# A change to a kernel

A Trainium2 kernel in raw Bass. Each change is traced through the code before it is run; then its result is given, and at the end why.

## The inputs

From the reference program:

~~~python
D_MODEL = 2048
BATCH = 1
SEQ = 128
DEPTH = 1
DEC_BATCH = 1
DEC_SEQ = 256
PAST_LEN = 128
GRID_W = 64
HEAD_DIM = 128
D_MIX = D_MODEL
D_ATTN = D_MIX // 2
D_CONV = D_MIX - D_ATTN
N_HEADS = D_ATTN // HEAD_DIM
N_KV_HEADS = 2
GQA_GROUP = N_HEADS // N_KV_HEADS
D_KV = N_KV_HEADS * HEAD_DIM
CONV_WIDTH = 3
N_EXPERTS = 16
EC_CAPACITY_FACTOR = 2
D_FF_EXPERT = D_MODEL // 2
Q_BLOCK = 128
ROPE_THETA = 10000.0
RMS_EPS = 1e-6
D_IN_PROJ = D_ATTN + 2 * D_KV + 3 * D_CONV
N_MOD = 6
kernel_name = "hybrid_attn_shortconv_ec_moe_dit_step"
_drawn_inputs = setup_inputs
def setup_inputs(seed: int = 0) -> dict:
    key = jax.random.key(seed)
    ks = jax.random.split(key, 24)
    f32 = jnp.float32
    nrm = lambda k, shape, s: jax.random.normal(k, shape, f32) * s
    d_in_s = D_MODEL ** -0.5
    return {
        "x_prompt": nrm(ks[0], (BATCH, SEQ, D_MODEL), 1.0),
        "x_sample": nrm(ks[1], (DEC_BATCH, DEC_SEQ, D_MODEL), 1.0),
        "cache_k": nrm(ks[2], (DEC_BATCH, DEPTH, PAST_LEN, N_KV_HEADS, HEAD_DIM), 1.0),
        "cache_v": nrm(ks[3], (DEC_BATCH, DEPTH, PAST_LEN, N_KV_HEADS, HEAD_DIM), 1.0),
        "c": nrm(ks[4], (DEC_BATCH, D_MODEL), 1.0),
        "c_ctx": nrm(ks[5], (D_MODEL,), 1.0),
        "w_ada": nrm(ks[6], (DEPTH, D_MODEL, N_MOD * D_MODEL), 0.5 * d_in_s),
        "b_ada": nrm(ks[7], (DEPTH, N_MOD * D_MODEL), 0.02),
        "g_norm1": 1.0 + nrm(ks[8], (DEPTH, D_MODEL), 0.02),
        "w_in": nrm(ks[9], (DEPTH, D_MODEL, D_IN_PROJ), d_in_s),
        "g_q": 1.0 + nrm(ks[10], (DEPTH, HEAD_DIM), 0.02),
        "g_k": 1.0 + nrm(ks[11], (DEPTH, HEAD_DIM), 0.02),
        "conv_w": nrm(ks[12], (DEPTH, CONV_WIDTH, D_CONV), CONV_WIDTH ** -0.5),
        "g_attn_out": 1.0 + nrm(ks[13], (DEPTH, D_ATTN), 0.02),
        "g_conv_out": 1.0 + nrm(ks[14], (DEPTH, D_CONV), 0.02),
        "w_out": nrm(ks[15], (DEPTH, D_MIX, D_MODEL), D_MIX ** -0.5),
        "g_norm2": 1.0 + nrm(ks[16], (DEPTH, D_MODEL), 0.02),
        "w_router": nrm(ks[17], (DEPTH, D_MODEL, N_EXPERTS), d_in_s),
        "w_gate": nrm(ks[18], (DEPTH, N_EXPERTS, D_MODEL, D_FF_EXPERT), d_in_s),
        "w_up": nrm(ks[19], (DEPTH, N_EXPERTS, D_MODEL, D_FF_EXPERT), d_in_s),
        "w_down": nrm(ks[20], (DEPTH, N_EXPERTS, D_FF_EXPERT, D_MODEL), D_FF_EXPERT ** -0.5),
    }
def setup_inputs(seed=0):
    import zlib
    import numpy as np
    out = dict(_drawn_inputs(seed))
    spreads = {}
    factors = {'g_norm1': 2.997, 'g_q': 8.0, 'g_attn_out': 8.0, 'g_conv_out': 8.0, 'g_norm2': 8.0}
    for name, (base, spread) in spreads.items():
        noise = np.random.default_rng([zlib.crc32(name.encode()), seed]).standard_normal(out[name].shape)
        drawn = base * np.exp(spread * noise) if base else spread * noise
        out[name] = __import__('jax').numpy.asarray(drawn.astype(out[name].dtype))
    for name, factor in factors.items():
        out[name] = (out[name] * factor).astype(out[name].dtype)
    return out
~~~

## The kernel

This version passes the check below. Parts that the changes do not touch are left out, as marked.

~~~python
from contextlib import ExitStack
import numpy as np
import concourse.bass as bass
from concourse import mybir
F32 = mybir.dt.float32
F32R = mybir.dt.float32r
ALU = mybir.AluOpType
ACT = mybir.ActivationFunctionType
AX_X = mybir.AxisListType.X
P = 128
D = 2048
KC = D // P
# ... lines 13 to 18 left out
D_ATTN = NH * HD
D_CONV = D - D_ATTN
AC = D_ATTN // P
CCH = D_CONV // P
D_KV = NKV * HD
N_MOD = 6
NE = 16
FF = D // 2
FC = FF // P
CAP_CTX, CAP_LAT = 2 * T_CTX // NE, 2 * T_LAT // NE
CAP = CAP_CTX + CAP_LAT
PAIRS = NE // 2
ES = 64
PW = 2 * ES
assert CAP <= ES
GRID_W = 64
EPS = 1e-6
SCALE = HD ** -0.5
SLOT = 4096
BLK = 512
UC = 256
UNIT = 8 * UC
RAW = 3
PARTS = 2
# ... lines 43 to 56 stand in the diff
ADDED = range(HERE, KC)
# ... lines 58 to 64 stand in the diff
SPARED = [35, 36]
PIECES = [(0, (k,)) for k in range(KC)] + [(1, (k,)) for k in range(KC)] + [(2, (2 * n, 2 * n + 1)) for n in range(KC // 2)]
PIECE_ENDS = [KC, 2 * KC, 2 * KC + KC // 2]
PIECE_SEM = [k % A_BUFS for k in range(KC)] + [k % B_BUFS for k in range(KC)] + 2 * [7, 8, 0, 1]
PIECE_FREE = [max(k - A_BUFS + 1, 0) for k in range(KC)] + [9, 10, 11, 12, 13, 14, 15, 16, 16] + [KC + k - B_BUFS + 1 for k in range(B_BUFS, KC)] + \
    [24, 25, 26, 28] + [33, 34, 35, 0]
START_LOADS = [*range(12), "u0", *range(12, 19), "u1", *range(19, 24), "u2", *range(24, 28), "u3", *range(28, 34), "u4", 34, 35, "u5", 36, 37, "u6", 38, 39, "u7"]
PIECES_AT = {(0, 2): [16, 17], (1, 2): [18, 19, 20], (2, 2): [21, 22], (3, 2): [23, 24, 25], (4, 2): [26, 27, 28, 29], (5, 0): [30, 31],
             (6, 2): [32, 33], (7, 2): [34], (9, 2): [37], (10, 2): [38, 39]}
TURN_AT = {(5, 1, 0): 1, (11, 0, 1): 2}
U_Q = 8
IDLE_FROM, IDLE_PIECE, IDLE_H = 8, 5, 12
ATT = 2
CTX_UNITS = NH // 2
ATT_UNITS = CTX_UNITS + NH
ATT_END = ATT + 6 + ATT_UNITS - 1
C_ID, C_ROPE, C_IOTA = 0, P, P + 256
C_OFF = C_IOTA + ES
C_ALL = C_OFF + 1
V_C, V_CTX, V_G1, V_G2, V_GA, V_GC, V_TAP = 0, 16, 32, 48, 64, 72, 80
V_ALL = V_TAP + 3 * CCH
MATS = [("g", 0), ("u", 0), ("g", 1), ("d", 0), ("u", 1), ("d", 1)]
PER_PAIR = 2 * len(MATS)
RING = 8
# ... lines 89 to 106 left out
def build(nc, x_prompt, x_sample, cache_k, cache_v, c, c_ctx, w_ada, b_ada, g_norm1, w_in, g_q, g_k, conv_w,
          g_attn_out, g_conv_out, w_out, g_norm2, w_router, w_gate, w_up, w_down, consts,
          y_prompt, y_sample, state_k, state_v):
    with ExitStack() as ctx:
        def sb(name, shape):
            return ctx.enter_context(nc.sbuf_tensor(name, shape, F32))
        def sem(name):
            return ctx.enter_context(nc.semaphore(name))
# ... lines 115 to 181 left out
        piece_bufs = [[ring[:, 4 + n // 2, n % 2 * D:n % 2 * D + 2 * BLOCKS[0][1]] for n in range(A_BUFS)],
                      [late[:, 0:b_width], hid[:, 0:b_width], hid[:, b_width:2 * b_width], *in_parts, ring[:, 7, 0:b_width], ring[:, 7, D:D + b_width]],
                      [ring[:, 7, 0:c_size], ring[:, 7, D:D + c_size], late[:, 0:c_size], hid[:, 0:c_size]]]
# ... lines 185 to 189 left out
        spared_sums = [hid[:, 2 * D // 2:3 * D // 2], hid[:, 3 * D // 2:4 * D // 2]]
        ada_buf = [ring[:, 7, 0:D], ring[:, 7, D:2 * D]]
        added_up = [ring[:, 6, 0:D], ring[:, 6, D:2 * D]]
        added_up_3 = [res[:, 0:D], res[:, D:2 * D]]
        early_up = [res[:, D:2 * D], res[:, 2 * D:3 * D]]
        chunk_3 = res[:, 2 * D:3 * D]
        x_copy = nc.dram_tensor("x_copy", (X_PARTS, P, X_PART), F32).ap()
# ... lines 197 to 202 left out
        cond = early[:, 0:32 * KC].rearrange("p (k n) -> p k n", k=KC)
# ... lines 204 to 235 left out
        g2_slots = res[:, KC * PW:KC * PW + D]
# ... lines 237 to 240 left out
        def row_block(tile, c):
            o = c % 2 * 2 * BLK + c // 2 * BLK
            return tile[:, o:o + BLK]
        rt = hid[:, rt_at:rt_at + 4 * BANK]
        lg_parts = rt[:, 0:T]
        RT = 64
        aff2 = rt[:, T:T + 2 * RT].rearrange("p (h e) -> p h e", h=2)
        work, mask, rank = (rt[0:RT, T + 2 * RT + n * T_LAT:T + 2 * RT + (n + 1) * T_LAT] for n in range(3))
        small_at = T + 2 * RT + 3 * T_LAT
        lg = rt[:, small_at:small_at + NT * NE].rearrange("p (n e) -> p n e", n=NT)
        r_small = rt[:, small_at + 64:small_at + 80]
        top8 = rt[0:RT, small_at + 96:small_at + 104]
        rstd2 = stat[:, 20:20 + NT]
        psum = ctx.enter_context(nc.psum_tensor("psum", [P, 8, BANK], F32))
        bank = [psum[:, i, :] for i in range(8)]
        ident_in, small_in, cache_in, wr_in = sem("ident_in"), sem("small_in"), sem("cache_in"), sem("wr_in")
        x_in = [sem(f"x_in{n}") for n in range(NT)]
        piece_in = [sem(f"piece_in{n}") for n in range(B_BUFS)]
        w_used, spared_added = sem("w_used"), sem("spared_added")
        start_rows_out, start_turned = sem("start_rows_out"), sem("start_turned")
        raw_landed = [sem(f"raw_landed{n}") for n in range(RAW)]
        hi_ready, lo_ready, unit_used = sem("hi_ready"), sem("lo_ready"), sem("unit_used")
        h_hi, h_parts_ready = sem("h_hi"), sem("h_parts_ready")
        normed, mix_hi = sem("normed"), sem("mix_hi")
# ... lines 265 to 271 stand in the diff
        moe_used, half_used, up_half_used = sem("moe_used"), sem("half_used"), sem("up_half_used")
        vec_turned, vec_ready, cond_ready = sem("vec_turned"), sem("vec_ready"), sem("cond_ready")
        x_turned, x_out_dve, x_out_act = sem("x_turned"), sem("x_out_dve"), sem("x_out_act")
        sq_ready, sq_added, sums_done = sem("sq_ready"), sem("sq_added"), sem("sums_done")
        var_ready, std_ready, inv_ready = sem("var_ready"), sem("std_ready"), sem("inv_ready")
        gains_ready, mod_rows_out, mod_turned, mod_read = sem("gains_ready"), sem("mod_rows_out"), sem("mod_turned"), sem("mod_read")
        h_dve, h_act = sem("h_dve"), sem("h_act")
        qkv_acc, qkv_out = sem("qkv_acc"), sem("qkv_out")
        conv_acc, conv_out = sem("conv_acc"), sem("conv_out")
        qk_ready, qk_turned, qkT_ready = sem("qk_ready"), sem("qk_turned"), sem("qkT_ready")
        score_done, max_ready, exp_done, prob_ready = sem("score_done"), sem("max_ready"), sem("exp_done"), sem("prob_ready")
        prob_turned, probT_ready, o_done, o_out = sem("prob_turned"), sem("probT_ready"), sem("o_done"), sem("o_out")
        osq_ready, osq_added = sem("osq_ready"), sem("osq_added")
        csq_ready, csq_added = sem("csq_ready"), sem("csq_added")
        mix_ready = sem("mix_ready")
        out_acc, x1_ready = sem("out_acc"), sem("x1_ready")
        sq2_ready, sq2_added = sem("sq2_ready"), sem("sq2_added")
        vecs_in, perm_moved, perm_ready, padded = sem("vecs_in"), sem("perm_moved"), sem("perm_ready"), sem("padded")
        router_ready = sem("router_ready")
        logits_done, logits_out, logits_turned, shifted, exp2_done, aff_ready = sem("logits_done"), sem("logits_out"), sem("logits_turned"), sem("shifted"), sem("exp2_done"), sem("aff_ready")
        aff_turned, rank_ready, rank_turned = sem("aff_turned"), sem("rank_ready"), sem("rank_turned")
        rows_turned, rows_out = sem("rows_turned"), sem("rows_out")
        first_gathered, first_xs = sem("first_gathered"), sem("first_xs")
        first_used, first_landed = sem("first_used"), sem("first_landed")
# ... lines 296 to 306 left out
        ada_rows = w_ada[0]
# ... lines 308 to 316 left out
        U_OUT = 2 * D // UC
# ... lines 318 to 336 left out
        def _(sp):
# ... lines 338 to 340 left out
            def piece_load(n):
# ... lines 342 to 347 left out
                if b < 2:
                    src = ada_rows[ks[0] * P:(ks[0] + 1) * P, 0:2 * D].rearrange("p (m n) -> p m n", m=2)[:, :, col:col + width]
                    sp.dma_start(piece_buf(n).rearrange("p (m n) -> p m n", m=2), src).then_inc(piece_in[PIECE_SEM[n]], 16)
                else:
                    for m in range(2):
                        src = ada_rows[ks[0] * P:(ks[-1] + 1) * P, m * D + col:m * D + col + width].rearrange("(k p) n -> p k n", p=P)
# ... lines 354 to 362 left out
            def wide_load(u, k, n, col, width):
                unit_start(u)
                sp.dma_start(raw_unit(u).rearrange("p (k n) -> p k n", k=n), in_rows[:, k:k + n, col:col + width])\
                    .then_inc(raw_landed[u % RAW], 16)
            for what in START_LOADS:
                if what in range(len(PIECES)):
                    piece_load(what)
                else:
                    u = int(what[1:])
                    wide_load(u, 2 * u, 2, 0, D_ATTN)
            def x_save(n):
                sp.dma_start(x_copy[n], res[:, n * X_PART:(n + 1) * X_PART]).then_inc(x_saved, 16)
            for u in range(U_Q, U_QKV):
                wide_load(u, 4 * (u - U_Q), 4, D_ATTN, 2 * D_KV)
                if u == U_Q:
                    sp.wait_ge(x_out_dve, 6)
                    sp.wait_ge(x_out_act, 6)
                if u > U_Q:
                    for n in range(2):
                        x_save(2 * (u - U_Q - 1) + n)
            def perm_move(m):
                sp.wait_ge(mod_rows_out, ORDER.index(m) + 1)
                for j in range(4):
                    for n in range(2):
# ... lines 387 to 397 stand in the diff
                dst = ring[:, slot, :].rearrange("p (k n) -> p k n", k=4)
                sp.dma_start(dst, src[:, q % 2 * 4:q % 2 * 4 + 4, :]).then_inc(moe_landed[q], 16)
            for s in range(U_CONV + U_OUT):
                if s < U_CONV:
                    unit_load(U_QKV + s, in_rows, s % 2, s // 6 * UC + (o_u, o_c, o_b)[s % 6 // 2])
                else:
                    b, half = OUT_UNITS[s - U_CONV]
                    unit_load(U_QKV + s, out_rows, half, b * UC)
                if s == CONV_ADDS[0]:
                    chunk_load(0)
                if s in FIRST_AT:
                    sp.wait_ge(unit_used, U_QKV + U_CONV)
                    first_load(FIRST_AT[s])
                if s - 4 in CONV_ADDS[:-1]:
                    chunk_load(CONV_ADDS.index(s - 4) + 1)
                if s - 4 == 18:
                    perm_move(4)
                if s - 4 == CONV_SUMS + 1:
                    sp.wait_ge(summed_3, 1)
                    sp.dma_start(res[:, 0:X_EARLY * X_PART].rearrange("p (n t) -> p n t", n=X_EARLY), x_copy[0:X_EARLY].rearrange("n p t -> p n t")).then_inc(x_back, 16)
                    perm_move(3)
                if s == X_LATE_AT:
                    sp.wait_ge(add_done, EARLY + 2)
                    sp.dma_start(res[:, X_EARLY * X_PART:].rearrange("p (n t) -> p n t", t=X_PART), x_copy[X_EARLY:].rearrange("n p t -> p n t")).then_inc(x_back, 16)
            def expert_load(pair, q, sub=None, mats=MATS, quarter=None):
# ... lines 423 to 426 left out
                else:
                    src = (gate_rows if what == "g" else up_rows)[bass.ds(pair * 2 * D + e * D + part * 1024, 1024), :]\
# ... lines 429 to 444 left out
            for slot in FIRST_LOADS:
                if slot == 7:
                    sp.wait_ge(add_done, 2 * len(ADDED))
                if slot == 6:
                    sp.wait_ge(ada_free, 2 + ADA_USES)
# ... lines 450 to 490 left out
            for b, (col, width) in enumerate(TAIL):
                cols = slice(col, col + width)
                sp.wait_ge(last_out, NT * b + 1)
                sp.dma_start(y_prompt[0, :, cols], y_rows[:, 0, cols]).then_inc(y_stored, 16)
                sp.wait_ge(last_out, NT * (b + 1))
                sp.dma_start(y_sample[0, :, cols].rearrange("(n p) d -> p n d", p=P), y_rows[:, 1:NT, cols]).then_inc(y_stored, 16)
            sp.wait_ge(y_stored, 16 * 2 * len(TAIL))
        @block.gpsimd
        def _(pool):
            nc.gpsimd.memset(ones, 1.0).then_inc(ada_free, 1)
            nc.gpsimd.memset(cond, 0.0).then_inc(ada_free, 1)
# ... lines 502 to 505 left out
            def ada_load(m, k, j, added=False):
                if added:
                    pool.wait_ge(add_done, 2 * (k - 2 - ADDED[0]) + 2)
                else:
                    pool.wait_ge(ada_free, k + (KC * STREAM.index(m) + 1))
                pool.dma_start(ada_buf[j], ada_rows[bass.ds(k * P, P), m * D:(m + 1) * D]).then_inc(ada_landed[j], 16)
# ... lines 512 to 520 left out
        def _(pe):
# ... lines 522 to 540 left out
            def ada(out, k, weights, first):
                for j in range(4):
                    last = mm(out[32 * j:32 * j + 32, :], cond[:, k, :], weights[:, j * BLK:(j + 1) * BLK], first, k == KC - 1)
# ... lines 544 to 549 left out
            def piece(n):
# ... lines 551 to 553 left out
                for kk, k in enumerate(ks):
                    for j in range(4):
                        at = (j // 2 * len(ks) + kk) * width + j % 2 * width // 2
                        last = mm(bank[0][32 * j:32 * j + 32, 0:width // 2], cond[:, k, :], piece_buf(n)[:, at:at + width // 2], k == 0, b < 2 and k == KC - 1)
                last.then_inc(w_used, 1)
            def start_sums():
                width = BLOCKS[2][1]
                for n in range(2):
                    for j in range(4):
                        cols = slice(j * width // 2, (j + 1) * width // 2)
                        last = mm(bank[0][32 * j:32 * j + 32, 0:width // 2], add_rows_of[:, 1 - n:33 - n], spared_sums[n][:, cols], False, n == 1)
# ... lines 565 to 573 left out
            for n in range(PIECE_ENDS[0]):
# ... lines 575 to 577 left out
                if n == KC // 2 - 1:
                    pe.wait_ge(ada_free, 2)
# ... lines 580 to 583 left out
            def event(m, k):
                i = STREAM.index(m)
                if k < KC:
                    t = KC * i + k
                    if k == 0 and i:
                        pe.wait_ge(mod_read, i)
                    pe.wait_ge(ada_landed[t % 2], 16 * (t // 2 + 1))
                    ada(bank[0], k, ada_buf[t % 2], k == 0).then_inc(ada_free, 1)
# ... lines 592 to 594 left out
            def partition_sums(out, sums, first, done):
                for n in range(2):
                    for j in range(4):
                        last = mm(out[32 * j:32 * j + 32, :], add_rows_of[:, 1 - n:33 - n], sums[n][:, j * BLK:(j + 1) * BLK], first and n == 0, n == 1)
                last.then_inc(done, 1)
# ... lines 600 to 689 left out
            def values(n):
# ... lines 691 to 694 left out
                for j, vj in enumerate(v):
                    last = mm(bank[7][:, 0:2 * P], vj, probT[:, j, :], j == 0, j == len(v) - 1)
                last.then_inc(o_done, 1)
            def half_chunk(u, j, half, values, ready=None, out=None):
                out = out or 1 + j
                for kk in range(8):
                    k = 8 * half + kk
                    if ready:
                        ready(k)
                    for wp, hh in THREE:
                        last = mm(bank[out][:, 0:T], weights_tile(u, kk, j, wp), values(hh, k),
                                  k == 0 and wp + hh == 0, k == KC - 1 and wp == 1)
                return last
            for s in range(U_CONV):
                u, g = U_QKV + s, s // 2 * 2
                pe.wait_ge(lo_ready, u + 1)
                for j in range(2):
                    if s and s % 2 == 0:
                        pe.wait_ge(conv_out, g + j - 1)
                    last = half_chunk(u, j, s % 2, lambda hh, k: hp[:, hh, k, :])
                    if j == 1:
                        last.then_inc(unit_used, 1)
                    elif s % 2:
                        last.then_inc(conv_acc, 1)
                if s in SETS_CONV:
# ... lines 720 to 726 stand in the diff
                    pe.wait_ge(mod_rows_out, ORDER.index(3) + 1)
                    turn_mod(bank[7], mod_rows[0])
                if 0 <= s - ATT < NT:
                    turn_qk(s - ATT)
                if 0 <= s - ATT - 3 < ATT_UNITS:
                    scores(s - ATT - 3)
                if 0 <= s - ATT - 4 < ATT_UNITS:
                    turn_prob(s - ATT - 4)
                if 0 <= s - ATT - 5 < ATT_UNITS:
                    values(s - ATT - 5)
                if s == ATT_END:
                    pe.wait_ge(osq_added, ATT_UNITS)
                    mm(bank[3][:, 0:T], ones, ssum[0], True, True).then_inc(sums_done, 1)
            def mixed(hh, k):
                return ap[:, hh, k, :] if k < AC else cp[:, hh, k - AC, :]
            def mix_wait(k):
                pe.wait_ge(mix_ready, k + 1)
            for n in range(4):
                b, half = OUT_UNITS[n]
                u = U_QKV + U_CONV + n
                pe.wait_ge(lo_ready, u + 1)
                for j in range(2):
                    if n == 0:
                        pe.wait_ge(conv_out, 23 + j)
# ... lines 751 to 769 left out
            def router(chunks):
                for k in chunks:
                    j = 32 * (k % 4)
                    pe.wait_ge(x1_ready, k + 1)
                    for n, (lo, hi) in enumerate(COLS):
# ... lines 775 to 785 left out
            def sums(squares, n):
                for t in range(NT):
                    last = mm(bank[4][:, 64 + t:65 + t], squares[:, t * P:(t + 1) * P], ones[:, 0:1], n == 0 and t == 0, n == 1)
                return last
            router(range(14, KC - 1))
            pe.wait_ge(sq2_added, KC - 1)
            sums(ssum2, 0)
            router(range(KC - 1, KC)).then_inc(logits_done, 1)
            pe.wait_ge(sq2_ready, KC)
            sums(sq2[1], 1).then_inc(sums_done, 1)
            pe.wait_ge(logits_out, 2)
            for t in range(NT):
                last = nc.tensor.transpose(bank[3][:, t * P:(t + 1) * P], lg_parts[:, t * P:(t + 1) * P], ident[:, :])
            last.then_inc(logits_turned, 1)
            rows_banks = [bank[n] for n in ROWS_BANKS]
            def rows_free(g):
                if g >= len(rows_banks):
                    pe.wait_ge(rows_out, g - len(rows_banks) + 1)
            def rows_src(g, j):
                return xT[:, g // NT * 4 + j, g % NT * P:(g % NT + 1) * P]
            turn_groups(range(5), rows_src, rows_banks, rows_turned, rows_free)
            pe.wait_ge(aff_ready, 1)
            for h in range(2):
                last = nc.tensor.transpose(bank[3][0:RT, h * P:(h + 1) * P], aff2[:, h, :], ident[:, :])
# ... lines 810 to 817 stand in the diff
                last = nc.tensor.transpose(bank[2][:, h * RT:(h + 1) * RT], rank[:, h * P:(h + 1) * P], ident[0:RT, 0:RT])
            last.then_inc(rank_turned, 1)
            def gather_rows(out, q, kks):
                for kk in kks:
                    k = 4 * q + kk
                    for t in range(NT):
                        last = mm(out[:, kk * PW:(kk + 1) * PW], h2_rows[:, t, k * P:(k + 1) * P],
                                  pick[:, t * PW:(t + 1) * PW], t == 0, t == NT - 1)
                return last
            def gather_quarter(q):
                gather_rows(bank[4 + q], q, range(4)).then_inc(gathered, 1)
            def gather(i):
                pe.wait_ge(pick_ready, i + 1)
                for q in range(4):
                    gather_quarter(q)
            def send_chunk(k, b):
                n, o = k // 4 % 2, k // 8 * BLK + k % 4 * P
                mm(bank[b][:, 0:T], y_sb[n][:, o:o + P], giveT[n], True, True).then_inc(sent, 1)
            def up_or_gate(slot, what, e, part, sub, gate_bank, at, kks=range(4)):
                for kk in (4 * sub + n for n in kks):
                    k = 8 * part + kk
                    for half in range(2):
                        off = kk % 4 * FF + half * BLK
                        last = mm(bank[gate_bank if what == "g" else 1][ES * half:ES * half + ES, :],
                                  xs[:, k, e * ES:(e + 1) * ES], ring[:, slot + at, off:off + BLK], k == 0, k == KC - 1)
                return last
            def down(slot, e, part):
                for j in range(4):
                    rows = actT[:, j * P + part * ES:j * P + (part + 1) * ES]
                    for c in range(4):
                        row = ES * (c % 2 ^ e)
                        off = j % 2 * D + c * BLK
# ... lines 850 to 855 left out
            def down_full(n):
                for jj in range(2):
                    pe.wait_ge(full_landed[2 * n + jj], 32)
                    for b, (col, width) in enumerate(TAIL):
# ... lines 860 to 918 left out
            def round_of(i, first=False, last_pair=False, turns_res=False):
# ... lines 920 to 925 left out
                for q in range(WIDE if first else 0, 2 * len(mats)):
# ... lines 927 to 934 left out
                    if part == 0 and what == "d":
                        if e == 1:
                            if first:
                                pe.wait_ge(mod_read, N_MOD - 2)
# ... lines 939 to 1019 left out
        def _(act_e):
# ... lines 1021 to 1037 left out
            a.wait_ge(ada_free, 2)
            nc.scalar.activation(cond[:, :, 0], vecT[:, V_CTX:V_CTX + KC], ACT.Silu)
            nc.scalar.activation(cond[:, :, 1], vecT[:, V_C:V_C + KC], ACT.Silu).then_inc(cond_ready, 1)
# ... lines 1041 to 1057 left out
            def h_block(b, first, more):
                first_k, end_k = BLOCKS[b][0] // P, sum(BLOCKS[b]) // P
                a.wait_ge(gains_ready, b + 1)
                for k in range(first_k + 1, end_k, 2):
                    for n, (lo, hi) in enumerate(COLS):
# ... lines 1063 to 1084 left out
            a.dma_start(perm_vec[:, 0:2, :].rearrange("p m (a b) -> p m a b", a=2),
                        b_ada[0, 3 * D:5 * D].rearrange("(m a p b) -> p m a b", m=2, a=2, p=P)).then_inc(vecs_in, 16)
# ... lines 1087 to 1245 left out
            for b, (first, width) in enumerate(TAIL):
# ... lines 1247 to 1249 left out
        def _(v):
            ch = Chain(v, dve_chain)
            tt, ts, stt = nc.vector.tensor_tensor, nc.vector.tensor_scalar, nc.vector.scalar_tensor_tensor
# ... lines 1253 to 1261 left out
            for k in range(KC):
# ... lines 1263 to 1265 left out
                else:
                    v.wait_ge(sq_added, k)
                    tt(ssum1, ssum1, sq1[k % 2], ALU.add).then_inc(sq_added, 1)
            roots = [0]
            def invert_root(out, sums, n, done=None):
                roots[0] += 1
                ts(out, sums, 1.0 / n, EPS, ALU.mult, ALU.add).then_inc(var_ready, 1)
# ... lines 1273 to 1279 left out
            invert_root(ssum1, bank[3][:, 0:T], D)
# ... lines 1281 to 1287 left out
            def mod_out(m):
# ... lines 1289 to 1292 left out
                ins = tt(mod3[:, m * KC:(m + 1) * KC, :].rearrange("p (j c) n -> p j c n", j=4), src[:, :, :, 0:2],
                         biasT[:, m * KC:(m + 1) * KC].rearrange("p (j c) -> p j c", j=4).unsqueeze(3).to_broadcast(four), ALU.add)
                ins.then_inc(mod_read, 1)
                v.wait_ge(mod_read, done)
            def gains(which, scale_m, row, chunks, done):
                lo, hi = chunks
                stt(gain[:, which, lo:hi, :], mod3[:, scale_m * KC + lo:scale_m * KC + hi, :], 1.0,
                    vecT[:, row + lo:row + hi].unsqueeze(2).to_broadcast([P, hi - lo, 2]), ALU.add, ALU.mult).then_inc(gains_ready, 1)
                v.wait_ge(gains_ready, done)
            def h_even(k):
                for n, (lo, hi) in enumerate(COLS):
                    last = ts(xhatT[:, k, lo:hi], xhatT[:, k, lo:hi], gain[:, 0, k, n:n + 1], mod3[:, k, n:n + 1], ALU.mult, ALU.add)
                last.then_inc(h_dve, 1)
            def h_block(b, first, more):
# ... lines 1307 to 1313 left out
                for m in range(2):
                    at = m * KC + first_k
                    last = tt(mod3[:, at:at + 2 * half, :].rearrange("p (h i) n -> p h i n", h=2), src[:, 2 * m:2 * m + 2, :, 0:2],
                              biasT[:, at:at + 2 * half].rearrange("p (h i) -> p h i", h=2).unsqueeze(3).to_broadcast([P, 2, half, 2]), ALU.add)
# ... lines 1318 to 1333 left out
            def piece_add(n):
# ... lines 1335 to 1337 left out
                for kk, k in enumerate(PIECES[n][1]):
                    for cc in range(2):
                        done = 4 * SPARED.index(n) + 2 * kk + cc
                        sums = spared_sums[cc].rearrange("p (m n) -> p m n", m=2)
                        if done < 2:
                            ts(sums, rows[:, :, kk, :], cond[:, k, cc:cc + 1], None, ALU.mult).then_inc(spared_added, 1)
                        else:
                            v.wait_ge(spared_added, done - 1)
                            stt(sums, rows[:, :, kk, :], cond[:, k, cc:cc + 1], sums, ALU.mult, ALU.add).then_inc(spared_added, 1)
# ... lines 1347 to 1353 left out
            def prep(b):
# ... lines 1355 to 1361 left out
                sums = stat[:, 0:2 * NT]
                ch.link(tt(squares, rows, rows, ALU.mult))
                ch.link(nc.vector.tensor_reduce(sums.rearrange("p (t h) -> p t h", t=NT), squares, AX_X, ALU.add))
                invert_root(sums, sums, HD)
                ch.link(tt(rows, rows, sums.rearrange("p (t h) -> p t h", t=NT).unsqueeze(3).to_broadcast(shape), ALU.mult))
                ch.link(tt(rows, rows, gqk[:, g0:g0 + HD].unsqueeze(1).unsqueeze(1).to_broadcast(shape), ALU.mult))
                table = rope.rearrange("p (t x) -> p t x", t=NT - 1)
                four = [P, NT - 1, 2, 32]
                for axis in range(2):
                    x1, x2 = (rows[:, 1:NT, :, 64 * axis + 32 * n:64 * axis + 32 * n + 32] for n in range(2))
                    cos, sin = (table[:, :, o + axis * 32:o + axis * 32 + 32].unsqueeze(2).to_broadcast(four) for o in (0, 64))
                    ta = [tmp[:, n * P:(n + 1) * P].rearrange("p (t h d) -> p t h d", t=NT - 1, d=32) for n in range(4)]
                    tt(ta[0], x1, cos, ALU.mult)
                    tt(ta[1], x2, sin, ALU.mult)
                    tt(ta[2], x1, sin, ALU.mult)
                    ch.link(tt(ta[3], x2, cos, ALU.mult))
                    tt(x1, ta[0], ta[1], ALU.subtract)
                    last = tt(x2, ta[2], ta[3], ALU.add)
                    if axis == 0:
                        ch.link(last)
                last.then_inc(qk_ready, 1)
                v.wait_ge(qk_ready, b + 1)
            def after_events(place):
                for m, k in EVENT_SETS[place]:
                    if k == KC - 1:
                        v.wait_ge(ada_free, 2 + KC * (STREAM.index(m) + 1))
                        copy(mod_rows[0], bank[0][:, :]).then_inc(mod_rows_out, 1)
# ... lines 1389 to 1403 stand in the diff
                    k, n = ADDED[i // 2], i % 2
                    t = 2 * KC + k
                    rows, sums = ada_buf[t % 2], added_up[n]
                    v.wait_ge(ada_landed[t % 2], 16 * (t // 2 + 1))
                    if i < 2:
                        ts(early_up[n], rows, cond[:, k, n:n + 1], None, ALU.mult).then_inc(add_done, 1)
                    elif i < EARLY:
                        v.wait_ge(add_done, i - 1)
                        stt(early_up[n], rows, cond[:, k, n:n + 1], early_up[n], ALU.mult, ALU.add).then_inc(add_done, 1)
                    elif i < EARLY + 2:
                        v.wait_ge(unit_used, U_QKV + U_CONV)
                        v.wait_ge(add_done, i - 1)
                        stt(sums, rows, cond[:, k, n:n + 1], early_up[n], ALU.mult, ALU.add).then_inc(add_done, 1)
                    else:
                        v.wait_ge(add_done, i - 1)
                        stt(sums, rows, cond[:, k, n:n + 1], sums, ALU.mult, ALU.add).then_inc(add_done, 1)
                adds[0] += count
            for n in range(U_QKV - U_Q):
                lo_part(U_Q + n + 1)
                prep(n)
            def taps(m):
                j = m % 2
                tap = [vecT[:, V_TAP + w * CCH + m:V_TAP + w * CCH + m + 1] for w in range(3)]
                v.wait_ge(conv_out, m // 2 * 6 + m % 2 + 4)
                ch.link(ts(cv, cu[:, j, :], tap[1], None, ALU.mult))
                for lo, hi in COLS:
                    last = stt(cv[:, lo + 1:hi], cu[:, j, lo:hi - 1], tap[0], cv[:, lo + 1:hi], ALU.mult, ALU.add)
                ch.link(last)
                for lo, hi in COLS:
                    last = stt(cv[:, lo:hi - 1], cu[:, j, lo + 1:hi], tap[2], cv[:, lo:hi - 1], ALU.mult, ALU.add)
# ... lines 1434 to 1450 left out
            def csq_add(m):
# ... lines 1452 to 1454 left out
                else:
                    v.wait_ge(csq_added, m)
                    tt(ssum[1], ssum[1], sq[1], ALU.add).then_inc(csq_added, 1)
# ... lines 1458 to 1461 left out
            def attn_norm(chunks):
                for k in chunks:
                    stt(mixT[:, k, :], mixT[:, k, :], vecT[:, V_GA + k:V_GA + k + 1], ssum[0], ALU.mult, ALU.mult)\
                        .then_inc(normed, 1)
            for s in range(U_CONV + 1):
# ... lines 1467 to 1473 left out
                if 0 <= n < ATT_UNITS:
# ... lines 1475 to 1481 left out
                    ts(stat[:, 12:14], stat[:, 10:12], -SCALE, None, ALU.mult).then_inc(max_ready, 1)
                if s < U_CONV:
                    lo_part(U_QKV + s + 1)
                    if s - 1 in SETS_CONV:
                        after_events(SETS_CONV[s - 1])
                    if s == CONV_SUMS + 1:
                        v.wait_ge(summed_3, 1)
# ... lines 1489 to 1494 left out
                if 0 <= n < ATT_UNITS:
# ... lines 1496 to 1498 left out
                    for i in range(2):
                        last = ts(prob[:, i, 0:keys], prob[:, i, 0:keys], stat[:, 16 + i:17 + i], None, ALU.mult)
                    last.then_inc(prob_ready, 1)
                n = s - ATT - 6
                if 0 <= n < ATT_UNITS:
# ... lines 1504 to 1509 left out
                    if n == 0:
                        tt(ssum[0][:, 0:P], sq[0][:, 0:P], sq[0][:, P:2 * P], ALU.add).then_inc(osq_added, 1)
                    elif n < CTX_UNITS:
                        v.wait_ge(osq_added, n)
                        ch.link(tt(sq[0][:, 0:P], sq[0][:, 0:P], sq[0][:, P:2 * P], ALU.add))
                        tt(ssum[0][:, 0:P], ssum[0][:, 0:P], sq[0][:, 0:P], ALU.add).then_inc(osq_added, 1)
                    elif n == CTX_UNITS:
                        copy(ssum[0][:, P:T], sq[0][:, P:T]).then_inc(osq_added, 1)
                    else:
                        v.wait_ge(osq_added, n)
                        tt(ssum[0][:, P:T], ssum[0][:, P:T], sq[0][:, P:T], ALU.add).then_inc(osq_added, 1)
# ... lines 1521 to 1536 left out
                if s in CONV_ADDS:
                    chunk_add(CONV_ADDS.index(s))
# ... lines 1539 to 1542 left out
            for k in range(CCH):
                stt(mixT[:, AC + k, :], mixT[:, AC + k, :], vecT[:, V_GC + k:V_GC + k + 1], ssum[1], ALU.mult, ALU.mult)\
# ... lines 1545 to 1551 left out
            v.wait_ge(x_back, 16)
            def x1_chunk(c):
                if (c + 1) * T > X_EARLY * X_PART:
                    v.wait_ge(x_back, 32)
# ... lines 1556 to 1560 left out
                for n, (lo, hi) in enumerate(COLS):
                    last = stt(xT[:, c, lo:hi], src[:, lo:hi], mod3[:, 2 * KC + c, n:n + 1], xT[:, c, lo:hi],
                               ALU.mult, ALU.add)
                last.then_inc(x1_ready, 1)
            def sq2_add(c):
# ... lines 1566 to 1568 left out
                tt(ssum2, ssum2, sq2[c % 2], ALU.add).then_inc(sq2_added, 1)
            def router():
# ... lines 1571 to 1573 left out
                v.wait_ge(vecs_in, 32)
                for m in range(2):
                    last = tt(perm_raw[:, m, :, :], perm_raw[:, m, :, :], perm_vec[:, m, :].unsqueeze(1).to_broadcast([P, 2, KC]), ALU.add)
                ch.link(last)
                stt(perm_raw[:, 1, :, :], perm_raw[:, 1, :, :], 1.0, perm_vec[:, 2, :].unsqueeze(1).to_broadcast([P, 2, KC]),
                    ALU.add, ALU.mult).then_inc(perm_ready, 1)
                for n in range(2):
                    tt(wr_gain3[n], wr, gain[:, 1, :, n:n + 1].to_broadcast([P, KC, NE]), ALU.mult)
                for n in range(2):
                    ch.link(tt(shift_prod.rearrange("p (k e) -> p k e", k=KC), wr,
                               mod3[:, 3 * KC:4 * KC, n:n + 1].to_broadcast([P, KC, NE]), ALU.mult))
                    ch.link(nc.vector.tensor_reduce(shift_sum[:, n, :], shift_prod.rearrange("p (k e) -> p e k", k=KC), AX_X, ALU.add))
                copy(shift_sum[:, 2, :], shift_sum[:, 1, :]).then_inc(router_ready, 1)
            for s in range(1, U_OUT + 1):
                if s == U_OUT:
                    sq2_add(KC - 2)
                for c in DRAINED[s]:
                    if c % 2:
                        x1_chunk(c)
                if 1 < s < U_OUT - 1:
                    lo_part(U_QKV + U_CONV + s + 1)
                for c in DRAINED[s]:
                    if c % 2 == 0:
                        x1_chunk(c)
# ... lines 1598 to 1604 stand in the diff
            copy(lg_parts[:, T_CTX:T], bank[6][:, T_CTX:T]).then_inc(logits_out, 1)
            v.wait_ge(sums_done, 4)
            roots[0] += 1
            ts(rstd2, bank[4][:, 64:64 + NT], 1.0 / D, EPS, ALU.mult, ALU.add).then_inc(var_ready, 1)
            v.wait_ge(logits_turned, 1)
            parts = bank[3][:, 0:T].rearrange("p (t j e) -> p t e j", t=NT, j=4)
            by_token = [P, NT, NE]
            ch.link(nc.vector.tensor_reduce(lg, parts[:, :, 0:NE, :], AX_X, ALU.add))
            v.wait_ge(std_ready, roots[0])
            nc.vector.reciprocal(rstd2, rstd2).then_inc(inv_ready, 1)
            v.wait_ge(inv_ready, 1)
            ch.link(tt(lg, lg, rstd2.unsqueeze(2).to_broadcast(by_token), ALU.mult))
            ch.link(tt(lg, lg, bank[4][:, 0:NT * NE].rearrange("p (t e) -> p t e", t=NT), ALU.add))
            ch.link(nc.vector.tensor_reduce(r_small[:, 0:3], lg, AX_X, ALU.max))
            tt(lg, lg, r_small[:, 0:3].unsqueeze(2).to_broadcast(by_token), ALU.subtract).then_inc(shifted, 1)
            v.wait_ge(exp2_done, 1)
            ch.link(nc.vector.tensor_reduce(r_small[:, 3:6], lg, AX_X, ALU.add))
            ch.link(nc.vector.reciprocal(r_small[:, 6:9], r_small[:, 3:6]))
            v.wait_ge(padded, 1)
            tt(aff2[:, 0:2, 0:NE], lg[:, 1:NT, :], r_small[:, 7:9].unsqueeze(2).to_broadcast([P, 2, NE]), ALU.mult)
            tt(aff2[:, 0, 2 * NE:3 * NE], lg[:, 0, :], r_small[:, 6:7].to_broadcast([P, NE]), ALU.mult).then_inc(aff_ready, 1)
            v.wait_ge(aff_ready, 1)
            def by_pair(ap):
                return ap[:, 0:6 * PAIRS].rearrange("p (i t e) -> p t i e", t=NT, e=2)
# ... lines 1629 to 1639 left out
            ch.link(ts(mask, work, 0.0, None, ALU.is_lt))
            ch.link(nc.vector.tensor_tensor_scan(rank, mask, mask, 0.0, ALU.add, ALU.bypass))
            stt(rank, rank, rank_off[0:RT], mask, ALU.add, ALU.mult).then_inc(rank_ready, 1)
# ... lines 1643 to 1664 left out
            def xs_out(i, quarters):
                v.wait_ge(perm_ready, 1)
                for q in quarters:
# ... lines 1668 to 1670 left out
                    for n, (lo, hi) in enumerate(((0, CAP_CTX), (CAP_CTX, ES))):
                        scale = perm_raw[:, 1, n, 4 * q:4 * q + 4].unsqueeze(2).unsqueeze(3).to_broadcast([P, 4, 2, hi - lo])
                        tt(dst[:, :, :, lo:hi], src[:, :, :, lo:hi], scale, ALU.mult).then_inc(xs_scaled, 1)
                    for n, (lo, hi) in enumerate(((0, CAP_CTX), (CAP_CTX, ES))):
                        shift = perm_raw[:, 0, n, 4 * q:4 * q + 4].unsqueeze(2).unsqueeze(3).to_broadcast([P, 4, 2, hi - lo])
                        v.wait_ge(xs_scaled, 8 * i + (2 * q + n - 1))
                        last = tt(dst[:, :, :, lo:hi], dst[:, :, :, lo:hi], shift, ALU.add)
                    last.then_inc(xs_ready, 1)
            def first_rows(gathered_in, kks, done):
# ... lines 1680 to 1684 left out
                for what, op in ((1, ALU.mult), (0, ALU.add)):
                    for n, (lo, hi) in enumerate(((0, CAP_CTX), (CAP_CTX, ES))):
# ... lines 1687 to 1691 left out
            def add(k, b):
                for n, (lo, hi) in enumerate(COLS):
                    last = stt(xT[:, k, lo:hi], bank[b][:, lo:hi], mod3[:, 5 * KC + k, n:n + 1], xT[:, k, lo:hi],
                               ALU.mult, ALU.add)
# ... lines 1696 to 1701 left out
            def weights_by_slot(i, n, out):
                v.wait_ge(give_turned, 2 * i + (n + 1))
                nc.vector.tensor_reduce(out, bank[2 + n][:, 0:T], AX_X, ALU.add)
                ts(pickT[n][:, :], bank[2 + n][:, 0:T], 0.0, None, ALU.is_gt).then_inc(giveT_ready, 1)
            def round_of(i, first=False, by_slot=False):
                for e in range(2):
                    product(i, e, 4 if e == 0 else 10)
                    if e == 0:
                        if not first:
                            for k in range(KC):
                                v.wait_ge(sent, 16 * i + (k - 15))
                                add(k, 4 + k % 4)
# ... lines 1714 to 1731 left out
            v.wait_ge(ada_free, 2 + ADA_USES)
# ... lines 1733 to 1740 left out
            for n, (lo, hi) in enumerate(((0, CAP_CTX), (CAP_CTX, ES))):
# ... lines 1742 to 1751 left out
            def add_rows(sends):
                for n in sends:
# ... lines 1754 to 1756 left out
                    tt(rows, bank[ROW_BANKS[n]][:, :], rows, ALU.add).then_inc(row_added, 1)
# ... lines 1758 to 1767 left out
            def y_scale(b):
                first, width = TAIL[b]
                v.wait_ge(moe_used, LAST + 2 * len(LAST_MATS) + b + 1)
                cols = slice(first, first + width)
                stt(y_all[:, cols], bank[TAIL_BANKS[b]][:, 0:width], slot_aff_last, g2_slots[:, cols], ALU.mult, ALU.mult).then_inc(tail_y, 1)
            def y_rest(b):
                first, width = TAIL[b]
                v.wait_ge(tail_hi, b + 1)
                cols = slice(first, first + width)
                tt(y_lo[:, cols], y_all[:, cols], y_hi[:, cols].bitcast(F32), ALU.subtract).then_inc(y_last, 1)
            def result(b, tiles):
                first, width = TAIL[b]
                for t in tiles:
                    v.wait_ge(sent, 16 * (PAIRS - 2) + NT * b + t + 1)
                    rows = y_rows[:, t, first:first + width]
                    tt(rows, bank[SENDS[NT * b + t]][:, 0:width], rows, ALU.add).then_inc(last_out, 1)
# ... lines 1784 to 1794 left out
    half = HD // 2
# ... lines 1796 to 1800 left out
        rows = ang[n * P:(n + 1) * P]
# ... lines 1802 to 1809 left out
_OUTS = [(1, T_CTX, D), (1, T_LAT, D), (1, 1, T_CTX, NKV, HD), (1, 1, T_CTX, NKV, HD)]
def kernel(**inputs):
# ... lines 1812 to 1819 left out
    for i, shape in enumerate(_OUTS):
# ... lines 1821 to 1824 left out
~~~

## The check

Each version is built for the chip and then run in the instruction-level simulator with its race detector on. The run must end, and the outputs must be finite and agree with the reference within bounds. A version can fail by a data race, a semaphore race, a deadlock, NaN or inf, wrong values, a read of memory that it has not written, or a refusal by the build. The simulator fills memory that was never written with NaN and refuses most reads of bytes that still belong to an earlier tile.

## Change 1, to the kernel above

~~~diff
--- before.py
+++ after.py
@@ -43,14 +43,14 @@
 BANK = 512
 COLS = [(0, T_CTX), (T_CTX, T)]
 STREAM = [2, 4, 5]
-HERE = 0
+HERE = 1
 EVENT_SETS = [[(m, k) for k in range(first, min(first + 2, KC + 1 if m < N_MOD - 1 else HERE))]
               for m in STREAM for first in range(0, KC + 1 if m < N_MOD - 1 else HERE, 2)]
 SETS_Q = [(14, 2)]
 SETS_KV = [(1, 3), (3, 2)]
-SETS_CONV = {s: 3 + n for n, s in enumerate([0, 1, 3, 4, 6, 7, 9, 10, 12, 13, 15, 16, 17, 18, 19])}
+SETS_CONV = {s: 3 + n for n, s in enumerate([0, 1, 3, 4, 6, 7, 9, 10, 12, 13, 15, 16, 17, 18, 19, 21])}
 ORDER = [2, 4, 3, 5]
-CONV_ADDS = [0, 1, 2, 3, 5, 7, 8, 9, 10, 12, 13, 14, 15, 16, 17, 18]
+CONV_ADDS = list(range(1, KC + 1))
 CONV_SUMS = 19
 X_PARTS = 6
 X_PART = KC * T // X_PARTS
@@ -58,7 +58,7 @@
 EARLY_ADDS = {20: 2, 21: 2, 22: 2}
 EARLY = 6
 X_EARLY, X_LATE_AT = 2, 30
-ADDS_AT = {s: 2 for s in (2, 4, 5, 6, 7, 8, 9, 10, 11, 12, 13)} | {3: 1, 14: 3}
+ADDS_AT = {s: 2 for s in (2, 4, 5, 7, 8, 9, 10, 11, 12, 13)} | {3: 1, 14: 3}
 ADA_USES = 2 * KC + HERE + 1
 BLOCKS = [(0, 768), (768, 768), (1536, 512)]
 A_BUFS, B_BUFS = 8, 9
@@ -265,7 +265,8 @@
         ada_landed = [sem("ada_landed0"), sem("ada_landed1")]
         ada_free = sem("ada_free")
         ones_set, add_done = sem("ones_set"), sem("add_done")
-        x_saved, x_back, chunk_in, add_done_3, summed_3 = sem("x_saved"), sem("x_back"), sem("chunk_in"), sem("add_done_3"), sem("summed_3")
+        x_saved, x_back, add_done_3, summed_3 = sem("x_saved"), sem("x_back"), sem("add_done_3"), sem("summed_3")
+        chunk_in = [sem("chunk_in0"), sem("chunk_in1")]
         moe_landed = [sem(f"moe_landed{n}") for n in range(WIDE)]
         tail_landed = [[sem(f"tail_landed{n}_{half}") for half in range(2)] for n in range(len(TAIL))]
         full_landed = [sem(f"full_landed{n}") for n in range(2 * FULL)]
@@ -387,11 +388,13 @@
                         sp.dma_start(perm_raw[64 * (j % 2):64 * (j % 2) + 64, m - 3, n, 8 * (j // 2):8 * (j // 2) + 8],
                                      mod_rows[0][32 * j + n:32 * j + n + 1, :]).then_inc(perm_moved, 16)
             def chunk_load(k):
-                if k:
-                    sp.wait_ge(add_done_3, 2 * k)
-                else:
-                    sp.wait_ge(x_saved, 16 * X_PARTS)
-                sp.dma_start(chunk_3, ada_rows[k * P:(k + 1) * P, 3 * D:4 * D]).then_inc(chunk_in, 16)
+                for half in range(2):
+                    if k:
+                        sp.wait_ge(add_done_3, 4 * (k - 1) + 2 * half + 2)
+                    else:
+                        sp.wait_ge(x_saved, 16 * X_PARTS)
+                    cols = slice(half * D // 2, (half + 1) * D // 2)
+                    sp.dma_start(chunk_3[:, cols], ada_rows[k * P:(k + 1) * P, 3 * D:4 * D][:, cols]).then_inc(chunk_in[half], 16)
             def first_load(slot):
                 q = WIDE_AT.index(slot // 2 * 2)
                 src = (up_rows if slot % 2 else gate_rows)[q // 2 * 1024:(q // 2 + 1) * 1024, :].rearrange("(p k) n -> p k n", k=8)
@@ -720,7 +723,7 @@
                     events(SETS_CONV[s])
                 if s == CONV_SUMS:
                     pe.wait_ge(ones_set, 3)
-                    pe.wait_ge(add_done_3, 2 * KC)
+                    pe.wait_ge(add_done_3, 4 * KC)
                     pe.wait_ge(o_out, ATT_UNITS)
                     partition_sums(bank[7], added_up_3, True, summed_3)
                 if s == CONV_SUMS + 1:
@@ -810,8 +813,7 @@
             last.then_inc(aff_turned, 1)
             turn_groups(range(5, 12), rows_src, rows_banks, rows_turned, rows_free)
             pe.wait_ge(add_done, 2 * len(ADDED))
-            pe.wait_ge(mod_read, 2)
-            partition_sums(bank[0], added_up, True, ada_free)
+            partition_sums(bank[0], added_up, False, ada_free)
             pe.wait_ge(rows_out, 8)
             pe.wait_ge(rank_ready, 1)
             for h in range(2):
@@ -1389,15 +1391,18 @@
                     if k == KC:
                         mod_out(m)
             def chunk_add(k):
-                v.wait_ge(chunk_in, 16 * (k + 1))
                 if k == 0:
                     v.wait_ge(x_saved, 16 * X_PARTS)
-                for n in range(2):
-                    if k == 0:
-                        ts(added_up_3[n], chunk_3, cond[:, k, n:n + 1], None, ALU.mult).then_inc(add_done_3, 1)
-                    else:
-                        v.wait_ge(add_done_3, 2 * k + n - 1)
-                        stt(added_up_3[n], chunk_3, cond[:, k, n:n + 1], added_up_3[n], ALU.mult, ALU.add).then_inc(add_done_3, 1)
+                for half in range(2):
+                    cols = slice(half * D // 2, (half + 1) * D // 2)
+                    v.wait_ge(chunk_in[half], 16 * (k + 1))
+                    for n in range(2):
+                        sums, rows = added_up_3[n][:, cols], chunk_3[:, cols]
+                        if k == 0:
+                            ts(sums, rows, cond[:, k, n:n + 1], None, ALU.mult).then_inc(add_done_3, 1)
+                        else:
+                            v.wait_ge(add_done_3, 4 * (k - 1) + 2 * half + n + 1)
+                            stt(sums, rows, cond[:, k, n:n + 1], sums, ALU.mult, ALU.add).then_inc(add_done_3, 1)
             adds = [0]
             def ada_add(count):
                 for i in range(adds[0], adds[0] + count):
@@ -1598,7 +1603,7 @@
                 for c in DRAINED[s - 1]:
                     if c < KC - 2:
                         sq2_add(c)
-                if s == 10:
+                if s == 6:
                     router()
                 ada_add(ADDS_AT.get(s, 0))
             v.wait_ge(logits_done, 1)
~~~

### Trace

1. Hunks in order.
 - `HERE` 0→1 gives mod 5 one PE event and makes `ADDED` 1..15. `SETS_CONV` gains s=21. `CONV_ADDS` becomes 1..16.
 - `ADDS_AT` loses s=6.
 - `chunk_in` becomes two semaphores.
 - `chunk_load` issues two half-width DMAs into `chunk_3` (`res[:, 2D:3D]`).
 - PE's wait becomes `add_done_3 >= 4*KC`.
 - PE's sum into bank 0 goes to `first=False`, and its `mod_read` wait is dropped.
 - `chunk_add` works by halves on `res[:, 0:2D]`.
 - `router()` moves from s=10 to s=6 of the out loop.

2. Event counts. Mods 2 and 4 give nine sets each (k 0..16 in twos). Mod 5 gives `range(0, 1, 2)`, one set `[(5, 0)]`, so 19 sets. `SETS_CONV` has 16 entries mapped to sets 3..18, and the earlier places hold sets 0..2. Set 16, (4,14) and (4,15), is at s=18; set 17, (4,16), at s=19; set 18, (5,0), at s=21. All are used once.

3. Add counts. `EARLY_ADDS` gives 6. `ADDS_AT` gives 10*2 + 1 + 3 = 24. The total is 30 = 2*15 = `2 * len(ADDED)`, which both the PE wait and the SP slot 7 wait ask for.

4. `ada_free` count. Two memsets, 33 events and one partition sum make 36. `2 + ADA_USES` = 2 + 32 + 1 + 1 = 36. It is reached exactly, by the partition sum.

5. Stream buffer reuse. (5,0) is t=32, buffer 0; PE waits `ada_landed[0] >= 16*17`, and t=0,2,..,32 are 17 loads. k=1 is t=33, buffer 1, last read by event 31. The unadded branch waits `ada_free >= k + 33` = 34 = 2 + 32 events, so event 31 is done. k=2 is t=34, buffer 0: 35 = 2 + 33, so event 32 is done. k=3 with `added`: `2*(3-2-1)+2` = 2, the two adds of k=1. k=15: 26, through the adds of k=13. Which calls pass `added=True` stands in left-out lines; both formulas are right for a call that switches at k-2 in `ADDED`.

6. Does the new event deadlock against the early adds? DVE at s=20 adds k=1, whose load needs event 31, at PE s=18. DVE at s=21 adds k=2, whose load needs the (5,0) event at PE s=21. PE at s=21 needs `lo_ready` for unit U_QKV+21, made by DVE's `lo_part(U_QKV + s + 1)` at s=20. Its `conv_out` wait is only for even s. Attention ends at `ATT_END` = 2+6+12-1 = 19. The event's `mod_read >= 2` comes from `mod_out(4)`, in DVE's `after_events` at s=20. PE at s=21 therefore needs nothing shown from DVE s=21, and no cycle appears. `after_events` for (5,0) runs neither branch, since k is neither 15 nor 16.

7. Accumulation in bank 0. `ada(..., k == 0)` starts all four quadrants with `first_mm`, 32 rows and 512 columns each. `partition_sums(..., False, ...)` then writes the same quadrants and columns without it. The Trainium skill's PSUM page says such a matmul adds where the bit is set, and the event set it. Rows agree: column 0 or 1 of `cond` and the one-hot windows `1-n:33-n`. Thus chunk 0 enters from PE and chunks 1..15 from the DVE sums.

8. Does anything overwrite bank 0 between s=21 and the sum? The row turns wait for `rows_out >= 8` before bank 2 is reused, and `range(5)` is turned without waiting on freed banks, which fits five row banks with group 7 the last on bank 2. With five, the last groups are 7..11, but `rows_free` before the sum reaches only 11-5+1 = 7, which covers groups 0..6. A row bank equal to 0 would already have been an unordered overwrite in the passing code, so bank 0 is outside that set. Logits use banks 5 and 6, router sums bank 4, turned logits bank 3, mod 3 bank 7. The out accumulators' banks are in left-out lines (751 to 769); this stays an open risk. The dropped `mod_read` wait is replaced by the event's own `pe.wait_ge(mod_read, i)` with i=2.

9. Chunk halves. Increments for chunk k run 4k+1, 4k+2 (half 0) and 4k+3, 4k+4 (half 1). Load of chunk 1 half 0 waits 2, half 1 waits 4; chunk 15 waits 58 and 60. Those are exactly the adds that read the previous contents. DVE for k=1: half 0 n=0 waits 1, half 1 n=1 waits 4; k=15 half 1 n=1 waits 60. Each is the earlier write of the same sums. The total of 64 equals `4 * KC`.

10. Can `chunk_in` be met by mixed loads? On one half's semaphore load k+1 starts only after the adds that waited for 16(k+1). One DMA per semaphore is in flight, so the DMA page's warning about shared semaphores does not bite.

11. Chunk timing. SP loads chunk 0 at s=1, after unit 1. At s=5 it waits for DVE's chunk 0 at s=1; at s=19 for chunk 14 at DVE s=15. DVE s=16 uses chunk 15. DVE at s-4 needs unit s-3, loaded before SP reaches that wait. PE's wait at s=19 needs DVE s=16. The chain advances, and the later start keeps `x_saved >= 96` in front of the writes to `res`. `early_up` is written at s=20 after `summed_3`, as the sums there require.

12. Router at s=6. It reads mod 3 and mod 4 values, whose work ends near conv s=21, and `perm_raw` from SP's s=22 and s=24 moves. The `vecs_in` wait remains. SP's late restore at s=30 needs `add_done >= 8`, met at out s=2, so no cycle through `router()` shows. Where `wr_gain3` and `shift_prod` lie, and the waits at the head of `router()`, are left out; a region freed only between s=6 and s=10 would race. DVE has already waited for all conv units at s=2 through `unit_used`, which covers the conv operands.

13. Weighing. All printed counts and orders agree. The riskiest access is the accumulation onto bank 0, closed by the event's `first_mm`, its `mod_read` wait and step 8 as far as the lines show. The remaining risks are an unseen user of bank 0 and the router's early writes, both possible and neither shown. The forecast is a pass.

Verdict before the run: it passes the check (chance of passing: 76 in 100).

### Result

The version passed the check.

## Why change 1 passed

A near version failed with a semaphore race:

~~~text
SemaphoreRace: DVE (I-6570) waits for semaphore $137 chunk_in >= 48, which can be met by SP (I-189) (incremented it to 48) and also by SP (I-191) (incremented it to 64): on hardware the wait may pass after either.
~~~

From that version to this one:

~~~diff
--- before.py
+++ after.py
@@ -266,5 +266,6 @@
         ada_free = sem("ada_free")
         ones_set, add_done = sem("ones_set"), sem("add_done")
-        x_saved, x_back, chunk_in, add_done_3, summed_3 = sem("x_saved"), sem("x_back"), sem("chunk_in"), sem("add_done_3"), sem("summed_3")
+        x_saved, x_back, add_done_3, summed_3 = sem("x_saved"), sem("x_back"), sem("add_done_3"), sem("summed_3")
+        chunk_in = [sem("chunk_in0"), sem("chunk_in1")]
         moe_landed = [sem(f"moe_landed{n}") for n in range(WIDE)]
         tail_landed = [[sem(f"tail_landed{n}_{half}") for half in range(2)] for n in range(len(TAIL))]
@@ -394,5 +395,5 @@
                         sp.wait_ge(x_saved, 16 * X_PARTS)
                     cols = slice(half * D // 2, (half + 1) * D // 2)
-                    sp.dma_start(chunk_3[:, cols], ada_rows[k * P:(k + 1) * P, 3 * D:4 * D][:, cols]).then_inc(chunk_in, 16)
+                    sp.dma_start(chunk_3[:, cols], ada_rows[k * P:(k + 1) * P, 3 * D:4 * D][:, cols]).then_inc(chunk_in[half], 16)
             def first_load(slot):
                 q = WIDE_AT.index(slot // 2 * 2)
@@ -1395,5 +1396,5 @@
                 for half in range(2):
                     cols = slice(half * D // 2, (half + 1) * D // 2)
-                    v.wait_ge(chunk_in, 16 * (2 * k + half + 1))
+                    v.wait_ge(chunk_in[half], 16 * (k + 1))
                     for n in range(2):
                         sums, rows = added_up_3[n][:, cols], chunk_3[:, cols]
~~~

The easiest place to break was the landing of the two half loads of `chunk_3`. Each chunk is now two DMAs, and the second half's DMA can be in flight while the first half's is. With one semaphore, a DVE wait for an intermediate value can be met by either DMA. The near version's message shows this: the wait `chunk_in >= 48` is chunk 1, half 0 under `16 * (2 * k + half + 1)`. It can be met by SP (I-189) or by SP (I-191), likely the loads of chunk 1's two halves, which start after `add_done_3` reaches 2 and 4; both can start before DVE's wait passes.

The passing lines are `.then_inc(chunk_in[half], 16)` and `v.wait_ge(chunk_in[half], 16 * (k + 1))`. On one half's semaphore the next load waits for `4 * (k - 1) + 2 * half + 2`, reached only by adds that come after DVE's wait on the previous load. So one DMA per semaphore is outstanding.

The rule comes from the message, and the DMA skill page agrees: two DMAs in flight sharing one semaphore can let a wait pass before the earlier has landed. It asks for one semaphore per in-flight slot.

The trace in hindsight. The forecast was right. Step 10 decided it: one load in flight per half semaphore, with step 9 giving the counts (64 = `4 * KC`, waits 2, 4, 58, 60).

Step 8's count that `rows_free` before the sum "reaches only 11-5+1 = 7, which covers groups 0..6" is right only for five row banks, as the step itself says: `ROWS_BANKS` is not printed, so five is a guess. Step 8 is false where it says that the row turns wait for `rows_out >= 8`: that wait stands after them and after the sum into bank 0, in front of the `rank` transposes into bank 2. Its claim that bank 0 is outside the set was inferred, not read.

Steps 5, 8 and 12 rested on left-out lines: the `added=True` calls, the out accumulators' banks, and the places of `wr_gain3` and `shift_prod`. The pass settles these for the simulator; it settles nothing about the chip.

To carry over. When one DMA is split into parts that can be in flight together, check that each part that is waited for on its own has its own semaphore and that its next load waits for the reader of the previous one.
